# A change to a kernel

A Trainium2 kernel in raw Bass. Each change is traced through the code before it is run; then its result is given, and at the end why.

## The inputs

From the reference program:

~~~python
D_MODEL = 1024
BATCH = 1
SEQ = 512
DEPTH = 2
N_MIXERS = 2
N_A_LAYERS = (DEPTH + 1) // 2
N_B_LAYERS = DEPTH // 2
DA_HEADS = 8
DA_HEAD_DIM = 64
DA_V_DIM = 2 * DA_HEAD_DIM
Q_BLOCK = 128
REL_BUCKETS = 32
REL_MAX_EXACT = REL_BUCKETS // 2
REL_MAX_DIST = 128
SGU_CHUNK = 128
SGU_WIDTH = D_MODEL
SGU_GROUPS = 8
SGU_GROUP_DIM = SGU_WIDTH // SGU_GROUPS
D_FF = 2816
N_MOD = 9
EPS = 1e-6
NEG_INF = -1e30
DEPTH_2 = 1
N_HGRN_LAYERS = (DEPTH_2 + N_MIXERS - 1) // N_MIXERS
N_ATTN_LAYERS = (DEPTH_2 - 1 + N_MIXERS - 1) // N_MIXERS
HGRN_HEAD_DIM = 128
HGRN_HEADS = D_MODEL // HGRN_HEAD_DIM
HGRN_CHUNK = 64
ATTN_HEADS = 16
ATTN_HEAD_DIM = D_MODEL // ATTN_HEADS
DILATED_GROUPS = ((128, 1), (512, 4), (2048, 16))
N_GROUPS = len(DILATED_GROUPS)
ATTN_BLOCK = 128
MLP_HIDDEN = 4 * D_MODEL
NORM_EPS = 1e-6
_drawn_inputs = setup_inputs
def setup_inputs(seed=0):
    out = dict(first_inputs(seed))
    for name, value in second_inputs(seed + 1).items():
        if name != "x":
            out[name + "_2"] = value
    return out
def setup_inputs(seed=0):
    import zlib
    import numpy as np
    out = dict(_drawn_inputs(seed))
    spreads = {}
    factors = {'attn_q_norm': 3.355,
     'attn_k_norm': 4.014,
     'attn_lq2': 7.506,
     'attn_lk2': 5.257,
     'sgu_ln_g': 2.996,
     'sgu_ln_b': 8.0,
     'norm_mix_2': 3.493,
     'norm_mlp_2': 11.484,
     'norm_final_2': 8.091,
     'hgrn_out_norm_2': 14.789}
    for name, (base, spread) in spreads.items():
        noise = np.random.default_rng([zlib.crc32(name.encode()), seed]).standard_normal(out[name].shape)
        drawn = base * np.exp(spread * noise) if base else spread * noise
        out[name] = __import__('jax').numpy.asarray(drawn.astype(out[name].dtype))
    for name, factor in factors.items():
        out[name] = (out[name] * factor).astype(out[name].dtype)
    return out
~~~

## The kernel

This version passes the check below. Parts that the changes do not touch are left out, as marked.

~~~python
import math
from contextlib import ExitStack
import numpy as np
import concourse.bass as bass
from concourse import mybir
F32 = mybir.dt.float32
F32R = mybir.dt.float32r
I32 = mybir.dt.int32
ACT = mybir.ActivationFunctionType
ALU = mybir.AluOpType
P = 128
D = 1024
S = 512
DB = D // P
# ... lines 15 to 19 left out
TW = 256
KB = 8
# ... lines 22 to 26 left out
HS = S // 2
# ... lines 28 to 73 left out
        self.pos, self.hi, self.lo, self.dv, self.mm, self.sv = [0], [0], [0], [0], [0], [0]
# ... lines 75 to 83 left out
class Op:
    def __init__(self, kind, wg=None, wu=None, w=None, layer=0, col=0, row=0, nb=0, kb=KB, ada=0, gate=None,
                 gain=None, shift=None, last=False, pre=None, early=0, std=None):
        self.kind, self.wg, self.wu, self.w, self.layer = kind, wg, wu, w, layer
# ... lines 88 to 115 stand in the diff
            ops.append(Op("down", w="attn_w_o", layer=0, row=0, kb=8, gate=(layer, 1), last=True, early=7))
        else:
            ops.append(Op("sgu"))
# ... lines 119 to 125 stand in the diff
    ops.append(Op("hgrn"))
    ops.append(Op("down", w="hgrn_w_out_2", layer=0, row=0, kb=8, gate=None, last=True, early=6))
    ops.append(Op("norm", gain=("vec", V_NORM2 + 8), shift=None))
    for g in range(4):
        ops.append(Op("upsq", w="mlp_w1_2", layer=0, col=g * D, nb=4, std=4 if g == 0 else 0))
# ... lines 131 to 134 left out
    down, ups = None, []
    for op, then in zip(ops, ops[1:]):
        op.then = then.kind
    for op in ops:
        op.t0, op.x0, op.n0, op.h0, op.v0, op.a0, op.c0 = t, x, n, h, v, a, c
# ... lines 140 to 153 left out
        elif op.kind == "upsq":
            t += 4
            v += 8
# ... lines 157 to 162 stand in the diff
            op.down = down
            if down is not None:
                down.pre = op.pre
# ... lines 166 to 172 left out
            t += 8
            a += 8
# ... lines 175 to 180 stand in the diff
NAT_BANKS = ((0, 1, 3, 6), (4, 5, 2, 7))
def attn_unit(u):
    return u // 6, u % 6
def attn_sequence():
    seq, later, convs, count = [], {}, [], [0]
    def after(k, step):
# ... lines 187 to 257 left out
def hgrn_sequence():
    seq, later, convs, count = [], {}, [], [0]
    def after(k, step):
# ... lines 261 to 269 left out
        kind, j = HG_TILES[u // 2]
# ... lines 271 to 326 left out
def build_program(nc, ins, out):
    ops, T = make_plan()
    with ExitStack() as ctx:
        def sb(name, shape, dt=F32):
            return ctx.enter_context(nc.sbuf_tensor(name, shape, dt))
# ... lines 332 to 334 left out
        h_hi = sb("h_hi", [P, DB * S], F32R)
        h_lo = sb("h_lo", [P, DB * S], F32R)
# ... lines 337 to 354 left out
        gain = sb("gain", [P, 2, 3, DB])
        half_gate = sb("half", [P, 2, 2, DB])
        cact = sb("cact", [P, DB])
        small = sb("small", [P, 64])
# ... lines 359 to 365 stand in the diff
        neg_lam = small[:, 4:5]
        one_lb = small[:, 8:16]
# ... lines 368 to 424 left out
        t_y22, t_y12, t_r1, t_r2 = [scr[:, c:c + 1024].rearrange("p (k t) -> p k t", k=4)
# ... lines 426 to 454 left out
        x_upd = sem("x_upd")
# ... lines 456 to 469 left out
        h_lo_s = sem("h_lo_s")
# ... lines 471 to 519 left out
        t_raw = sem("t_raw")
        t_cast = sem("t_cast")
        t_ok = sem("t_ok")
# ... lines 523 to 573 left out
        def w_at(w, t, kb, c0=0, c1=TW):
# ... lines 575 to 597 left out
        def h_quarter(h, k, half):
            return h[:].rearrange("p (k t) -> p k t", t=S)[:, 4 * k:4 * k + 4, half * HS:half * HS + HS]
        block = ctx.enter_context(nc.Block())
        @block.sync
        def _(sp):
# ... lines 603 to 611 left out
            def ada_step(s):
                layer, m = ada_block(s // 8)
                kb = s % 8
                sp.wait_ge(mod_ok, 1)
                if s >= 4:
                    sp.wait_ge(ada_ch, s - 3)
                sp.dma_start(ada_raw[:, s % 4, :], ins["ada_w"][layer][kb * P:(kb + 1) * P, m * D:(m + 1) * D])\
                  .then_inc(ada_in[s % 4], 16)
# ... lines 620 to 633 left out
            def small_rows(k0, k1):
                for name, layer, grp, r0, n in rows[k0:k1]:
                    src = ins[name] if layer is None else ins[name][layer]
                    sp.dma_start(vrow[r0:r0 + n, grp, :], src.rearrange("(r n) -> r n", n=P)).then_inc(cst_in, 16)
            first_w = ins["ada_w"][0].rearrange("(k p) n -> p k n", p=P)
            def first_a(q):
                sp.dma_start(ada_a[:, 2 * q:2 * q + 2, :], first_w[:, 2 * q:2 * q + 2, TW:4 * TW]).then_inc(ada_a_in[q], 16)
            def first_b(q):
                sp.dma_start(ada_b[q], first_w[:, 2 * q:2 * q + 2, D:2 * D]).then_inc(ada_b_in[q], 16)
            sp.dma_start(c_row, ins["c"][0].rearrange("(r n) -> r n", n=P)).then_inc(c_in, 16)
            sp.dma_start(ident[:], ins["consts"][:, 0:P]).then_inc(c_in, 16)
            sp.dma_start(ada_pe, first_w[:, :, 0:TW]).then_inc(ada_pe_in, 16)
            first_a(0)
            sp.dma_start(x_nat, ins["x"][0].rearrange("(t p) d -> p t d", p=P)).then_inc(xin, 16)
# ... lines 648 to 650 left out
            sp.wait_ge(ada_dv_ok, 3)
            first_b(1)
            small_rows(0, 9)
            sp.wait_ge(ada_dv_ok, 6)
            first_b(2)
            small_rows(9, len(rows))
            sp.wait_ge(init_p, 9)
            sp.wait_ge(sq_done, 4)
            first_b(3)
            weight(0, 0, tile_src("ffn1_wg", 0, 0, KB)[:, :, 0:TW], skip_wait=True)
            sp.wait_ge(ada_pe_ok, 1)
            weight(1, 1, tile_src("ffn1_wu", 0, 0, KB)[:, :, 0:TW], skip_wait=True)
# ... lines 663 to 669 stand in the diff
                    def pair(i):
                        weight(0, op.t0 + 2 * i, wg[:, :, bass.ds(i * TW + op.col, TW)])
                        weight(1, op.t0 + 2 * i + 1, wu[:, :, bass.ds(i * TW + op.col, TW)])
                    if not first:
# ... lines 674 to 681 stand in the diff
                            pair(i + 1)
                        for s in steps[RING - 1:]:
                            ada_step(s)
                    if first:
                        sp.wait_ge(bias_sb, 2)
                        sp.dma_start(bias_rows, b_strip).then_inc(bias_d, 16)
                elif op.kind in ("down", "upsq"):
                    kb = op.kb if op.kind == "down" else KB
                    row = op.row if op.kind == "down" else 0
                    col = op.col if op.kind == "upsq" else 0
                    w = tile_src(op.w, op.layer, row, kb)
# ... lines 693 to 703 stand in the diff
                            if op.t0 == 8:
                                sp.wait_ge(bias_d, 16)
                                for hd in range(4 * i + 2 * s, 4 * i + 2 * s + 2):
                                    src = bass.AP(tensor=bias_rows.tensor, offset=hd * STRIP, ap=[[0, P], [1, STRIP]])
                                    sp.dma_start(bias_rep[hd], src).then_inc(bias_d, 16)
                elif op.kind == "attn":
                    w = tile_src("attn_w_qkv", 0, 0, KB)
                    for i in range(12):
                        if i == 2:
                            sp.wait_ge(x_upd, op.x0)
                            sp.wait_ge(bias_d, 16 * (1 + HEADS))
                            for hd in range(HEADS):
                                src = bass.AP(tensor=bias_rep.tensor, offset=hd * P * STRIP + P - 1,
                                              ap=[[STRIP - 1, P], [1, S]])
                                sp.dma_start(at_bias[:, hd, :], src).then_inc(bias_d, 16)
                        col = (i % 3) * D + (i // 3) * TW
# ... lines 720 to 731 left out
                elif op.kind == "final":
                    for tb in range(TB):
                        sp.wait_ge(fin_a, tb + 1)
                        sp.wait_ge(fin_c, tb + 1)
                        sp.dma_start(out[0, tb * P:(tb + 1) * P, :], fin_nat[:, tb, :]).then_inc(out_d, 16)
                    sp.wait_ge(out_d, 16 * TB)
        @block.gpsimd
        def _(pool):
            for t in range(n_tiles):
                if t in tiles.seven:
# ... lines 742 to 744 left out
                    for j, n, k in ((0, 0, 0), (1, 1, 0), (2, 1, 1), (5, 0, 1)):
                        pool.wait_ge(w_hi, tiles.hi[t] + j + 1)
# ... lines 747 to 907 left out
        def _(act):
# ... lines 909 to 955 left out
            def seven_act(op, t):
# ... lines 957 to 985 left out
                else:
                    conv_half(t % 2, t + 2, 0)
                    for b in range(2):
                        seven_one(op, t, b)
# ... lines 990 to 1001 stand in the diff
                        for j in range(4):
                            cast_piece(t, j)
# ... lines 1004 to 1011 left out
            def square(n, kb, x_count, pre=None, npre=0):
                act.wait_ge(x_upd, x_count)
# ... lines 1014 to 1016 left out
                if pre is not None:
                    if kb >= 2:
                        act.wait_ge(pre_ssq_done, 5 * npre + max(1, kb - 2))
                    act.activation(pre_sq[:, kb % 2, :], blk(x, kb), ACT.Square, scale=vec[:, pre + kb:pre + kb + 1])\
                       .then_inc(pre_sq_done, 1)
            def square_half(n, kb, half, x_count, pre=None, npre=0):
                cols = slice(half * HS, half * HS + HS)
                act.wait_ge(x_upd, x_count)
                act.wait_ge(ssq_done, 9 * n + kb - 2)
                act.activation(last_square(n, kb, half), blk(x, kb)[:, cols], ACT.Square).then_inc(sq_done, 1)
                if pre is not None:
                    act.wait_ge(pre_ssq_done, 5 * npre + kb - 2)
# ... lines 1029 to 1042 left out
            def h_high(op, half, kb):
                k = 8 * half + kb
                act.wait_ge(h_t, op.h0 + k + 1)
# ... lines 1046 to 1068 left out
            for tb in range(TB):
                act.activation(x[:, tb * D:(tb + 1) * D], x_nat[:, tb, :], ACT.Square,
                               accum_out=stat[:, 8 + tb:9 + tb]).then_inc(sq_done, 1 if tb < TB - 1 else 7)
            act.wait_ge(sq_done, 10)
# ... lines 1073 to 1079 stand in the diff
                    if op.kind == "final":
                        for half in range(2):
                            if half:
                                square_half(op.n0, 7, 1, late.x0 + 10)
# ... lines 1084 to 1096 left out
                    if late is None:
                        act.wait_ge(ssum_mm, 2)
                        act.activation(ps[6][:], ps[6][:], ACT.Ln, bias=eps, scale=1.0 / D).then_inc(ln_ok, 1)
# ... lines 1100 to 1103 left out
                        for kb in range(DB):
                            act.wait_ge(h_t, op.h0 + 2 * kb + 2)
# ... lines 1106 to 1140 left out
                elif op.kind == "up":
                    for i in range(0, op.nb // 2):
                        if 2 * i >= op.std:
# ... lines 1144 to 1155 stand in the diff
                        for b in range(2):
                            if 2 * i + 2 == op.std < op.nb:
                                cast_piece(op.t0 + op.std, 4 + b)
                            act.wait_ge(v_done, 2 * i + (op.v0 + b + 3))
                            act.activation(blk(a_hi_t, 2 * i + b), ps[2 + b][:], ACT.Copy).then_inc(a_hi_s, 1)
                        if 2 * i + 2 == op.std < op.nb:
# ... lines 1162 to 1176 stand in the diff
                                act.wait_ge(v_done, 4 * i + (op.v0 + m + 3))
                                act.activation(blk(a_hi_t, 4 * i + m), ps[m][:], ACT.Copy).then_inc(a_hi_s, 1)
                            conv_at(s, nxt + s, i, 2)
                elif op.kind == "down":
                    if op.last:
                        act.preload_act_table_set("natural_log_exp_and_others")
                    for t in range(3 if op.last else 4):
                        if op.early and t == 0:
                            conv(0, nxt)
                        if op.last:
                            for b in range(2):
                                square(op.n0, 2 * t + b, op.x0 + 2 * t + b + 1, op.pre, pres)
                                if op.then == "final":
# ... lines 1190 to 1195 stand in the diff
                            if op.then == "final":
                                gained(ops[-1], kb, slice(0, HS))
                elif op.kind == "attn":
                    attn_act(act, op, conv, inverse_root)
                elif op.kind == "sgu":
                    act.wait_ge(h_lo_s, op.h0)
# ... lines 1202 to 1223 left out
        def attn_dve(dve, op, link):
            def combine(n):
# ... lines 1226 to 1229 left out
                dve.scalar_tensor_tensor(s[:, 0, 0:K], s[:, 0, 0:K], st[:, 4:5], s[:, 1, 0:K],
                                         ALU.mult, ALU.add).then_inc(at_ok, 1)
# ... lines 1232 to 1266 left out
        def hgrn_dve(dve, op, link):
# ... lines 1268 to 1275 left out
            def update(j, s):
# ... lines 1277 to 1288 left out
                low = (h - 1, h) if near else (h - 1, 0)
                up = (2 * h - 1, 0) if near else (2 * h - 1, h)
# ... lines 1291 to 1314 left out
            for step in hgrn_sequence():
# ... lines 1316 to 1345 left out
                elif step[0] == "lo":
# ... lines 1347 to 1349 left out
                    hi, lo = blk(a_hi_t, hd).bitcast(F32), blk(a_lo_t, hd)
# ... lines 1351 to 1354 left out
        def _(dve):
            links = [0]
            def link(ins_):
                links[0] += 1
                ins_.then_inc(chain, 1)
                dve.wait_ge(chain, links[0])
# ... lines 1361 to 1382 left out
            def x_half(op, kb, half):
# ... lines 1384 to 1389 left out
                if op.gate:
                    ins_ = dve.scalar_tensor_tensor(xb, acc, gate_col(op, kb), xb, ALU.mult, ALU.add)
                else:
                    ins_ = dve.tensor_tensor(xb, acc, xb, ALU.add)
# ... lines 1394 to 1405 left out
            def h_low(op, half, kb):
# ... lines 1407 to 1409 left out
                if op.shift:
                    hi = blk(h_hi, kb)[:, cols].bitcast(F32)
# ... lines 1412 to 1416 left out
            def ada_step(s):
                acc, src = ada_acc[:, (s // 8) % 4, :], ada_raw[:, s % 4, :]
                kb = s % 8
                dve.wait_ge(ada_in[s % 4], 16 * (s // 4 + 1))
                if kb == 0:
                    if s >= 32:
                        dve.wait_ge(ada_red, s // 8 - 3)
                    dve.tensor_scalar(acc, src, cact[:, kb:kb + 1], None, ALU.mult).then_inc(ada_ch, 1)
                else:
                    dve.wait_ge(ada_ch, s)
                    dve.scalar_tensor_tensor(acc, src, cact[:, kb:kb + 1], acc, ALU.mult, ALU.add).then_inc(ada_ch, 1)
                if kb == 7:
                    g = s // 8
                    k = g - next(o.groups[0] for o in ops if o.groups and g in o.groups)
                    dve.wait_ge(ada_ch, s + 1)
                    if g:
                        dve.wait_ge(ada_red, g)
                    link(dve.transpose(ada_t, acc))
                    dve.tensor_reduce(ada_r[:, 32 * k:32 * k + 32], ada_t.rearrange("p (c i) -> p c i", i=32),
                                      mybir.AxisListType.X, ALU.add).then_inc(ada_red, 1)
# ... lines 1437 to 1464 left out
            def row(acc, src, kb, done):
                if kb == 0:
                    ins_ = dve.tensor_scalar(acc, src, cact[:, kb:kb + 1], None, ALU.mult)
                else:
                    dve.wait_ge(ada_dv_ok, done)
                    ins_ = dve.scalar_tensor_tensor(acc, src, cact[:, kb:kb + 1], acc, ALU.mult, ALU.add)
# ... lines 1471 to 1535 left out
            def piece_sum(t, j):
                if j == 3:
# ... lines 1538 to 1540 left out
                    ins_ = dve.tensor_tensor(quarter_bank(6), raw_quarter(t, 1, 0), raw_quarter(t, 0, 0), ALU.subtract)
                elif j == 4:
                    ins_ = dve.tensor_tensor(quarter_bank(7), raw_quarter(t, 0, 1), quarter_bank(6), ALU.subtract)
                else:
                    ins_ = dve.tensor_tensor(quarter_bank(6), raw_quarter(t, 1, 1), quarter_bank(6), ALU.subtract)
# ... lines 1546 to 1550 left out
            def row_sum(t, s, r):
# ... lines 1552 to 1554 left out
                if r == 0:
                    dve.wait_ge(st_mm, tiles.mm[t] + 6)
                    dve.tensor_tensor(bc[:], bc[:], kept, ALU.add).then_inc(st_fin, 1)
                else:
                    dve.wait_ge(blk_mm, 2 * (t + 1))
                    dve.tensor_tensor(d[:].rearrange("p (h t) -> p h t", h=2), bcast(a[:, 0:HS], [[0, 2], [1, HS]]),
                                      kept.rearrange("p (h t) -> p h t", h=2), ALU.add).then_inc(st_fin, 1)
# ... lines 1562 to 1578 left out
            def seven_dve(op, t):
# ... lines 1580 to 1597 left out
                else:
                    row_sum(t, s, 1)
                    for b in range(2):
# ... lines 1601 to 1641 stand in the diff
                    late = op.down
                    if late is None:
                        continue
# ... lines 1645 to 1676 left out
                elif op.kind == "up":
                    for i in range(0, op.nb // 2):
# ... lines 1679 to 1683 left out
                        if 2 * i >= op.std:
                            seven_dve(op, op.t0 + 2 * i)
                            seven_dve(op, op.t0 + 2 * i + 1)
                            continue
# ... lines 1688 to 1695 stand in the diff
                            piece_low(op.t0 + op.std, 3)
                            piece_sum(op.t0 + op.std, 4)
# ... lines 1698 to 1702 left out
                        if turn:
                            piece_low(op.t0 + op.std, 4)
                            piece_sum(op.t0 + op.std, 6)
                        for b in range(2):
                            dve.wait_ge(a_hi_s, 2 * i + (op.a0 + b + 1))
                            dve.tensor_tensor(blk(a_lo_t, 2 * i + b), ps[2 + b][:],
# ... lines 1709 to 1714 stand in the diff
                    for i in range(0, 2):
                        for s in range(2):
                            if 2 * i + s >= op.std:
                                seven_dve(op, op.t0 + 2 * i + s)
                                continue
                            for m in (2 * s, 2 * s + 1):
                                dve.wait_ge(act1, 4 * i + (op.v0 + m + 1))
                                dve.tensor_tensor(ps[m][:], blk(hidden, 4 * i + m), ps[m][:], ALU.mult)\
                                   .then_inc(v_done, 1)
                                dve.wait_ge(a_hi_s, 4 * i + (op.a0 + m + 1))
# ... lines 1725 to 1731 stand in the diff
                        xb = blk(x, nb)
                        acc = ps[nb if op.early and nb < 4 else 4 + nb % 2]
                        if op.gate:
                            ins_ = dve.scalar_tensor_tensor(xb, acc[:], gate_col(op, nb), xb, ALU.mult, ALU.add)
# ... lines 1736 to 1741 stand in the diff
                            piece_sum(after.t0, 4)
                        if nb == 7 and after.std == 0:
                            piece_low(after.t0, 4)
                            piece_sum(after.t0, 6)
# ... lines 1746 to 1755 left out
                elif op.kind == "sgu":
# ... lines 1757 to 1775 left out
                    for tb in range(TB):
                        v = sg_v[:, tb, :]
                        dve.tensor_scalar(v, v, stat[:, 2 * tb:2 * tb + 1], stat[:, 12 + tb:13 + tb],
                                          ALU.subtract, ALU.mult).then_inc(sg_vn, 1)
                    for g in range(8):
# ... lines 1781 to 1783 left out
                        dve.scalar_tensor_tensor(b_s, ps[4 + g // 4][:, (g % 4) * P:(g % 4 + 1) * P], sg_b[:, g:g + 1],
                                                 b_s, ALU.mult, ALU.add).then_inc(sg_t2, 1)
                    dve.wait_ge(sg_t2, 8)
                    def low(g):
                        dve.wait_ge(a_hi_s, op.a0 + g + 1)
                        dve.tensor_tensor(blk(a_lo_t, g), sq[:, g % 2, :], blk(a_hi_t, g).bitcast(F32),
                                          ALU.subtract).then_inc(a_lo_s, 1)
# ... lines 1791 to 1809 left out
        def attn_pe(pe, op, first, unit_part, v_part, w_half):
# ... lines 1811 to 1818 left out
            for step in attn_sequence():
# ... lines 1820 to 1883 left out
                elif step[0] == "wo":
                    _, s, b, k0, k1 = step
# ... lines 1886 to 1893 left out
        def hgrn_pe(pe, op, npre, first, unit_part, v_part, w_half):
            for step in hgrn_sequence():
# ... lines 1896 to 1916 left out
                elif step[0] == "lev":
# ... lines 1918 to 1931 left out
                    if 1 <= s <= LEVELS:
# ... lines 1933 to 1935 left out
                        for n in range(4):
                            k0 = n * P
# ... lines 1938 to 1940 left out
                    elif s == LEVELS + 1:
                        if j:
                            pe.wait_ge(o_root, 8 + 2 * j)
                        for n in range(4):
                            k0 = hg_at(n // 2, 2 * (n % 2))
                            mm = pe.matmul(ps[4][:, n * P:(n + 1) * P], K[:, k0:k0 + P], Q[:, k0 + P:k0 + 2 * P],
                                           start=True, stop=True)
                    elif s == LEVELS + 2:
# ... lines 1949 to 1951 left out
                        for b in range(2):
                            for c in range(2):
                                k0, q0 = hg_at(b, c), hg_at(b, 2)
# ... lines 1955 to 1981 left out
                elif step[0] == "wo":
                    _, s, b, k0, k1 = step
# ... lines 1984 to 1992 left out
        def _(pe):
# ... lines 1994 to 2002 left out
            def unit(dst, t, b, m_hi, m_lo, kbs=KB, wait_k=None, tile=None, sums=None):
# ... lines 2004 to 2009 left out
                for kb in range(kbs):
                    if tile is not None and kb % 4 == 0:
                        w_half(tile, kb // 4)
                    last = pe.matmul(dst, w_at(w_lo_t, t, kb, b * P, (b + 1) * P), blk(m_hi, kb),
# ... lines 2014 to 2017 left out
            def unit_part(dst, t, b, m_hi, m_lo, k0, k1, kbs, tile=None):
# ... lines 2019 to 2026 left out
                for kb in range(k0, k1):
                    last = pe.matmul(dst, w_at(w_lo_t, t, kb, b * P, (b + 1) * P), blk(m_hi, kb),
                                     start=False, stop=kb == kbs - 1)
                return last
            def seven_tile(t, s, ready, clear):
                a, bc, d = seven_banks(s)
                low, high = slice(0, HS), slice(HS, S)
                pe.wait_ge(st_fin, 2 * tiles.sv[t] - 2 * (t - 1 in tiles.seven))
                for j in range(PIECES):
                    if j in (0, 1, 2, 5):
                        pe.wait_ge(w_lo, tiles.lo[t] + (2, 3, 4, 0, 0, 5)[j])
                    else:
                        pe.wait_ge(st_dv, tiles.dv[t] + SUMS[j] + 1)
                    if j < 3:
                        clear(j)
                    elif j == 3:
                        pe.wait_ge(st_snap, 4 * tiles.sv[t] + 1)
                    elif j == 4:
                        pe.wait_ge(st_snap, 4 * tiles.sv[t] + 2)
                    elif j == 6:
                        pe.wait_ge(st_snap, 4 * tiles.sv[t] + 4)
                    if j == 1 and ready:
                        pe.wait_ge(t_ok, ready)
                    dst = (a[:, low], bc[:, high], d[:, low], a[:, low], bc[:, high], bc[:, low], a[:, low])[j]
                    turned_ = {1: 0, 3: 1, 6: 2, 2: 3}
                    if j in turned_:
                        m_hi = [t_hi_t[:, turned_[j], kb] for kb in range(4)]
                        m_lo = [t_lo_t[:, turned_[j], kb] for kb in range(4)]
                    else:
                        k0, cols = {0: (0, low), 4: (4, high), 5: (4, low)}[j]
                        m_hi = [blk(h_hi, k0 + kb)[:, cols] for kb in range(4)]
                        m_lo = [blk(h_lo, k0 + kb)[:, cols] for kb in range(4)]
                    w_h, w_l = piece(w_hi_q, t, j), piece(w_lo_q, t, j)
                    for kb in range(4):
                        pe.matmul(dst, w_h[:, kb], m_hi[kb], start=j < 3 and kb == 0, stop=False, skip_group_check=True)
                        pe.matmul(dst, w_h[:, kb], m_lo[kb], start=False, stop=False, skip_group_check=True)
                    for kb in range(4):
                        mm = pe.matmul(dst, w_l[:, kb], m_hi[kb], start=False, stop=kb == 3, skip_group_check=True)
                    if j < 6:
                        mm.then_inc(st_mm, 1)
                    else:
                        mm.then_inc(blk_mm, 2)
            def v_part(dst, t, tb, tile=None):
                for kb in range(KB):
# ... lines 2071 to 2075 left out
                    last = pe.matmul(dst, h_lo[:, tok], w_at(w_hi_t, t, kb), start=False, stop=kb == KB - 1)
                return last
            def nat_unit(t, half_, banks, tile=None):
                for tb in (2 * half_, 2 * half_ + 1):
                    for kb in range(KB):
# ... lines 2081 to 2086 left out
                        last = pe.matmul(dst, h_lo[:, tok], w_at(w_hi_t, t, kb), start=False, stop=kb == KB - 1)
# ... lines 2088 to 2174 left out
            def start_units(op):
                w_half(op.t0, 0)
                for kb in range(KB):
# ... lines 2178 to 2180 left out
                    for b in range(2):
                        c0, c1 = b * P, (b + 1) * P
                        pe.matmul(ps[b][:], w_at(w_hi_t, 0, kb, c0, c1), blk(h_hi, kb), start=kb == 0, stop=False)
                        pe.matmul(ps[b][:], w_at(w_lo_t, 0, kb, c0, c1), blk(h_hi, kb), start=False, stop=False)
                    pe.wait_ge(h_lo_s, 2 * kb + 2)
# ... lines 2186 to 2211 left out
            for grp, (c0, n) in enumerate(((0, 72), (128, 72), (V_LN, V_COLS - V_LN))):
                mm = pe.transpose(ps[1][:, c0:c0 + n], vrow[0:n, grp, :], ident[0:n, 0:n])
# ... lines 2214 to 2220 stand in the diff
                    npre += op.pre is not None
                elif op.kind == "up":
                    prior, last_up = last_up, op
                    for i in range(0, op.nb // 2):
                        if 2 * i >= op.std:
                            for s in range(2):
                                def clear(j):
# ... lines 2228 to 2232 left out
                                    elif i == 0:
                                        if j:
                                            pe.wait_ge(x_upd, op.x0 + j - 2)
                                    elif j == 0:
# ... lines 2237 to 2245 stand in the diff
                            pe.wait_ge(small_in, 16 * 10)
                            pe.matmul(ps[6][0:HEADS, :], b_table, b_onehot[:, 0:S], start=True, stop=True)
                            pe.matmul(ps[5][0:HEADS, 0:P], b_table, b_onehot[:, S:STRIP], start=True, stop=True)\
# ... lines 2249 to 2251 left out
                        for s in range(2):
                            t = op.t0 + 2 * i + s
                            if norm.pre and i == 0 and s == 1 and op.col == 0:
                                pe.wait_ge(pre_root, npre)
# ... lines 2256 to 2263 left out
                            for b in range(2):
# ... lines 2265 to 2267 left out
                                    pe.wait_ge(a_lo_s, 2 * i + (op.a0 + b - 1))
                                unit(ps[2 * s + b][:], t, b, h_hi, h_lo, tile=None if b else t,
# ... lines 2270 to 2277 stand in the diff
                            if 2 * i + s >= op.std:
                                def clear(j):
# ... lines 2280 to 2282 left out
                                        pe.wait_ge(a_lo_s, op.a0 + 4 * i + j - 2)
                                    elif i == 0:
# ... lines 2285 to 2291 stand in the diff
                                pe.wait_ge(v_done, op.v0)
                                first_units(op, norm, npre - 1)
# ... lines 2294 to 2297 left out
                elif op.kind == "down":
                    a0 = op_operand(op)
                    for i in range(0, 2):
                        for s in range(2):
                            t = op.t0 + 2 * i + s
                            if op.last and i == s == 1:
                                w_half(t, 1)
                                for b in range(2):
                                    pe.wait_ge(x_upd, op.x0 + 5 + b)
# ... lines 2307 to 2327 left out
                            if i == s == 0:
                                w_half(t, 0)
                                for b in range(2):
                                    if t - 1 in tiles.seven:
                                        if last_up.kind == "up":
                                            pe.wait_ge(act1, last_up.v0 + last_up.nb - 1 + b)
# ... lines 2334 to 2421 left out
~~~

## The check

Each version is built for the chip and then run in the instruction-level simulator with its race detector on. The run must end, and the outputs must be finite and agree with the reference within bounds. A version can fail by a data race, a semaphore race, a deadlock, NaN or inf, wrong values, a read of memory that it has not written, or a refusal by the build. The simulator fills memory that was never written with NaN and refuses most reads of bytes that still belong to an earlier tile. The race detector takes semaphore waits and drains, with what follows from them, as order. Queue order serves between TensorE's matmuls and transposes, except in the row-tile case below; on another engine it does not order a compute instruction's write after an earlier compute instruction's read, whatever the distance. It also counts as data races, when nothing orders them, two engines on one PSUM bank and 32-partition quadrant, reads included; two matmuls from different row tiles of one tiling mode into one bank and quadrant; and two Pool instructions in which different Q7 cores both read or both write the same 16 partitions, the cores being counted from each operand's start partition. A wait on an engine's compute instruction covers its earlier compute instructions. Most reads of SBUF or PSUM bytes last written under another tensor's name are refused, padding included.

## Change 1, to the kernel above

~~~diff
--- before.py
+++ after.py
@@ -88,28 +88,36 @@
         self.col, self.row, self.nb, self.kb, self.ada = col, row, nb, kb, ada
         self.gate, self.gain, self.shift, self.last, self.pre = gate, gain, shift, last, pre
         self.early, self.then, self.groups, self.std = early, None, None, std
+        self.stage, self.turns = 0, False
 def ada_block(g):
     return (0, 2 + g) if g < 7 else (1, g - 7)
 def ada_steps(op, i):
     pairs = op.nb // 2
     return range(op.c0 + op.ada * i // pairs, op.c0 + op.ada * (i + 1) // pairs)
+def down_steps(op, nb):
+    per = 2 if op.last else 1
+    return range(op.c0 + min(op.ada, per * nb), op.c0 + min(op.ada, per * nb + per))
 def make_plan():
     ops = []
-    def ffn(layer, which, gate, ada, std=(8, 8, 6)):
+    def ffn(layer, which, gate, ada, std=(8, 8, 6), down_ada=0):
         k0 = 0
         for g, nb in enumerate((8, 8, 6)):
             ops.append(Op("up", wg=f"{which}_wg", wu=f"{which}_wu", layer=layer, col=k0, nb=nb,
                           ada=ada[g], std=std[g]))
             if ada[g]:
                 ops.append(Op("adafin"))
-            ops.append(Op("down", w=f"{which}_wd", layer=layer, row=k0, kb=nb, gate=(layer, gate), last=g == 2))
+            ops.append(Op("down", w=f"{which}_wd", layer=layer, row=k0, kb=nb, gate=(layer, gate), last=g == 2,
+                          ada=down_ada))
             k0 += nb * P
     def norm(layer, i):
         ops.append(Op("norm", gain=("gain", layer, i), shift=(layer, i),
                       pre=V_LN + 48 if layer == 1 and i == 0 else None))
     for layer in range(2):
         norm(layer, 0)
-        ffn(layer, "ffn1", 0, (20, 16, 12))
+        if layer == 0:
+            ffn(layer, "ffn1", 0, (24, 24, 16), down_ada=8)
+        else:
+            ffn(layer, "ffn1", 0, (16, 0, 0), (8, 0, 0))
         norm(layer, 1)
         if layer == 0:
             ops.append(Op("attn"))
@@ -119,7 +127,7 @@
             ops.append(Op("down", w="sgu_w_out", layer=0, row=0, kb=8, gate=(layer, 1), last=True))
         norm(layer, 2)
         if layer == 0:
-            ffn(layer, "ffn2", 2, (8, 16, 8))
+            ffn(layer, "ffn2", 2, (24, 0, 0), (8, 0, 0))
         else:
             ffn(layer, "ffn2", 2, (0, 0, 0), (4, 0, 0))
     ops.append(Op("norm", gain=("vec", V_NORM2), shift=None, pre=V_LN + 56))
@@ -157,6 +165,7 @@
             a += 8
         elif op.kind == "down":
             t += 4
+            c += op.ada
             x += 10 if op.last else 8
             down = op
         elif op.kind in ("norm", "final"):
@@ -175,6 +184,13 @@
         elif op.kind == "hgrn":
             t += 16
             a += 8
+    stage = 0
+    for before, op in zip([None] + ops, ops):
+        if op.kind in ("up", "upsq") and op.std < op.nb:
+            if op.std or ops[ops.index(op) - 2].std:
+                stage += 1
+                before.turns = not op.std
+            op.stage = stage
     return ops, t
 RING = 4
 AT_WO_EARLY = 6
@@ -359,7 +375,7 @@
         eps_ones = sb("eps_ones", [P, P])
         eps_sq = sb("eps_sq", [P, 1])
         fold = sb("fold", [P, 32])
-        ada_r = sb("ada_r", [P, 3 * 32])
+        ada_r = sb("ada_r", [P, 4 * 32])
         eps = small[:, 0:1]
         qk_gain = small[:, 1:3]
         sub_gain = small[:, 3:4]
@@ -663,7 +679,9 @@
             sp.dma_start(blk64[:], ins["consts"][:, P:2 * P]).then_inc(pat_in, 16)
             sp.dma_start(fold[:], ins["consts"][:, C_FOLD:C_FOLD + 32]).then_inc(pat_in, 16)
             for op in ops:
-                if op.kind == "up":
+                if op.kind == "norm":
+                    norm_x0 = op.x0
+                elif op.kind == "up":
                     wg = tile_src(op.wg, op.layer, 0, KB)
                     wu = tile_src(op.wu, op.layer, 0, KB)
                     first = op.t0 == 0
@@ -674,8 +692,8 @@
                         pair(0)
                     for i in range(op.nb // 2):
                         steps = ada_steps(op, i) if op.ada else ()
-                        if op.ada and op.wg == "ffn2_wg" and op.col == i == 0:
-                            sp.wait_ge(x_upd, op.x0)
+                        if op.ada and op.col == i == 0 and not first:
+                            sp.wait_ge(x_upd, norm_x0)
                         for s in steps[:RING - 1]:
                             ada_step(s)
                         if i + 1 < op.nb // 2:
@@ -693,11 +711,15 @@
                     for i in range(0, 2):
                         for s in range(2):
                             weight(s, op.t0 + 2 * i + s, w[:, :, bass.ds(i * 2 * TW + (col + s * TW), TW)], kb)
+                            if op.ada:
+                                for nb in (4 * i + 2 * s, 4 * i + 2 * s + 1):
+                                    for step in down_steps(op, nb):
+                                        ada_step(step)
                             if op.t0 == mask_t0 and s == 1:
                                 if i == 0:
                                     sp.wait_ge(sg_go, 8)
                                     sp.wait_ge(ada_red, 16)
-                                    sp.wait_ge(t_ok, 4)
+                                    sp.wait_ge(t_ok, 12)
                                 c0, c1 = (0, 4 * S) if i == 0 else (4 * S, LEVELS * S)
                                 sp.dma_start(scr[:, 8192 + c0:8192 + c1], ins["consts"][:, C_MASK + c0:C_MASK + c1])\
                                   .then_inc(mix_d, 16)
@@ -990,12 +1012,9 @@
                     for b in range(2):
                         seven_two(op, t, b)
                     conv_half(t % 2, t + 2, 1)
-            def cast_t(n):
-                act.wait_ge(t_raw, t_stage[0] + n + 1)
+            def cast_t(stage, n):
+                act.wait_ge(t_raw, 4 * (stage - 1) + n + 1)
                 act.copy(t_hi_t[:, n], (t_r1, t_r2, t_y12, t_r1)[n]).then_inc(t_cast, 1)
-                if n == 3:
-                    t_stage[0] += 4
-            t_stage = [0]
             def conv(slot, t):
                 if t in tiles.seven:
                     if t - 1 not in tiles.seven:
@@ -1073,7 +1092,7 @@
             for kb in range(DB):
                 x_block(kb)
             pres = 0
-            for op in ops:
+            for op, after in zip(ops, ops[1:] + [None]):
                 nxt = op.t0 + 2
                 if op.kind in ("norm", "final"):
                     late = op.down
@@ -1144,12 +1163,10 @@
                             seven_act(op, op.t0 + 2 * i)
                             seven_act(op, op.t0 + 2 * i + 1)
                             continue
-                        if i == 1 and 0 < op.std < op.nb:
-                            cast_t(3)
                         conv_at(0, nxt, i, 2)
                         if i == 0 and 0 < op.std < op.nb:
                             for n in range(3):
-                                cast_t(n)
+                                cast_t(op.stage, n)
                         for b in range(2):
                             act.wait_ge(blk_mm, 4 * i + (2 * (op.t0 + 1) + b + 1))
                             act.activation(blk(hidden, 4 + (2 * i + b) % 4), ps[b][:], ACT.Silu).then_inc(act1, 1)
@@ -1162,15 +1179,14 @@
                             cast_piece(op.t0 + op.std, 6)
                         else:
                             conv_at(1, nxt + 1, i, 2)
+                        if i == 0 and 0 < op.std < op.nb:
+                            cast_t(op.stage, 3)
                 elif op.kind == "upsq":
                     for i in range(0, 2):
                         for s in range(2):
                             if 2 * i + s >= op.std:
                                 seven_act(op, op.t0 + 2 * i + s)
                                 continue
-                            if i == 1:
-                                for n in (0, 1, 2) if s == 0 else (3,):
-                                    cast_t(n)
                             for m in (2 * s, 2 * s + 1):
                                 act.wait_ge(blk_mm, 4 * i + (2 * op.t0 + m + 1))
                                 act.activation(blk(hidden, 4 * i + m), ps[m][:], ACT.Relu).then_inc(act1, 1)
@@ -1190,6 +1206,9 @@
                                     gained(ops[-1], 2 * t + b, slice(0, S))
                         if not (op.early and t == 0):
                             conv(t % 2, nxt + t)
+                        if op.turns:
+                            for n in {1: (0, 1, 2), 2: (3,)}.get(t, ()):
+                                cast_t(after.stage, n)
                     if op.last:
                         for kb in (6, 7):
                             square_half(op.n0, kb, 0, op.x0 + kb + 1, op.pre, pres)
@@ -1601,41 +1620,36 @@
                         seven_mul(op, t, b)
                     for b in range(2):
                         seven_low(op, t, b)
-            def t_step(op, n):
-                def plus(dst, a, b, op_):
-                    return dve.tensor_tensor(dst, a, b, op_)
-                def both(k, half):
-                    return h_quarter(h_hi.bitcast(F32), k, half), h_quarter(h_lo.bitcast(F32), k, half)
+            def t_op(stage, k):
+                seen = 4 * (stage - 1)
+                hi = [h_quarter(h_hi.bitcast(F32), k2, half) for k2, half in ((1, 1), (0, 1), (0, 0), (1, 0))]
+                lo = [h_quarter(h_lo.bitcast(F32), k2, half) for k2, half in ((1, 1), (0, 1), (0, 0), (1, 0))]
                 def low(i, raw):
-                    dve.wait_ge(t_cast, t_stage[0] + i + 1)
+                    dve.wait_ge(t_cast, seen + i + 1)
                     dve.tensor_tensor(t_lo_t[:, i], raw, t_hi_t[:, i].bitcast(F32), ALU.subtract).then_inc(t_ok, 1)
-                if n == 0:
-                    dve.wait_ge(h_lo_s, op.h0)
-                    hi, lo = both(1, 1)
-                    link(plus(t_y22, hi, lo, ALU.add))
-                    hi, lo = both(0, 1)
-                    link(plus(t_y12, hi, lo, ALU.add))
-                    hi, lo = both(0, 0)
-                    link(plus(t_r1, t_y12, hi, ALU.subtract))
-                elif n == 1:
-                    hi, lo = both(0, 0)
-                    plus(t_r1, t_r1, lo, ALU.subtract).then_inc(t_raw, 1)
-                    dve.wait_ge(t_raw, t_stage[0] + 1)
-                    plus(t_r2, t_y22, t_r1, ALU.subtract).then_inc(t_raw, 1)
-                    plus(t_y12, t_y22, t_y12, ALU.subtract).then_inc(t_raw, 1)
-                elif n == 2:
-                    hi, lo = both(1, 0)
+                if k == 0:
+                    link(dve.tensor_tensor(t_y22, hi[0], lo[0], ALU.add))
+                elif k == 1:
+                    link(dve.tensor_tensor(t_y12, hi[1], lo[1], ALU.add))
+                elif k == 2:
+                    link(dve.tensor_tensor(t_r1, t_y12, hi[2], ALU.subtract))
+                elif k == 3:
+                    dve.tensor_tensor(t_r1, t_r1, lo[2], ALU.subtract).then_inc(t_raw, 1)
+                elif k == 4:
+                    dve.wait_ge(t_raw, seen + 1)
+                    dve.tensor_tensor(t_r2, t_y22, t_r1, ALU.subtract).then_inc(t_raw, 1)
+                elif k == 5:
+                    dve.tensor_tensor(t_y12, t_y22, t_y12, ALU.subtract).then_inc(t_raw, 1)
+                elif k == 6:
                     low(0, t_r1)
-                    dve.wait_ge(t_raw, t_stage[0] + 2)
-                    dve.wait_ge(t_ok, t_stage[0] + 1)
-                    link(plus(t_r1, hi, t_r2, ALU.subtract))
-                    plus(t_r1, t_r1, lo, ALU.add).then_inc(t_raw, 1)
+                elif k == 7:
+                    dve.wait_ge(t_raw, seen + 2)
+                    dve.wait_ge(t_ok, seen + 1)
+                    link(dve.tensor_tensor(t_r1, hi[3], t_r2, ALU.subtract))
+                elif k == 8:
+                    dve.tensor_tensor(t_r1, t_r1, lo[3], ALU.add).then_inc(t_raw, 1)
                 else:
-                    low(1, t_r2)
-                    low(2, t_y12)
-                    low(3, t_r1)
-                    t_stage[0] += 4
-            t_stage = [0]
+                    low(k - 8, (t_r2, t_y12, t_r1)[k - 9])
             pres, pre_norm = 0, None
             for op, after in zip(ops, ops[1:] + [None]):
                 if op.kind == "norm":
@@ -1688,8 +1702,9 @@
                         for s in ada_steps(op, i) if op.ada else ():
                             ada_step(s)
                         if 0 < op.std < op.nb:
-                            for n in (0, 1, 2) if i == 0 else (3,):
-                                t_step(op, n)
+                            dve.wait_ge(h_lo_s, op.h0)
+                            for k in range(6) if i == 0 else (9, 10, 11):
+                                t_op(op.stage, k)
                         turn = 2 * i + 2 == op.std < op.nb
                         if turn:
                             piece_sum(op.t0 + op.std, 3)
@@ -1709,6 +1724,9 @@
                                               blk(a_hi_t, 2 * i + b).bitcast(F32), ALU.subtract).then_inc(a_lo_s, 1)
                         if turn:
                             piece_low(op.t0 + op.std, 6)
+                        elif 0 < op.std < op.nb:
+                            for k in (6, 7, 8):
+                                t_op(op.stage, k)
                         if pre_norm and op.t0 == pre_norm.t0:
                             scale_x(pre_norm, range(3 * i, min(3 * i + 3, DB)))
                 elif op.kind == "upsq":
@@ -1725,7 +1743,6 @@
                                 dve.tensor_tensor(blk(a_lo_t, 4 * i + m), ps[m][:],
                                                   blk(a_hi_t, 4 * i + m).bitcast(F32), ALU.subtract)\
                                    .then_inc(a_lo_s, 1)
-                            t_step(op, 2 * i + s)
                 elif op.kind == "down":
                     for nb in range(6 if op.last else DB):
                         dve.wait_ge(blk_mm, 2 * op.t0 + nb + 1)
@@ -1736,6 +1753,13 @@
                         else:
                             ins_ = dve.tensor_tensor(xb, acc[:], xb, ALU.add)
                         ins_.then_inc(x_upd, 1)
+                        for step in down_steps(op, nb) if op.ada else ():
+                            ada_step(step)
+                        if op.turns:
+                            if nb == 0:
+                                dve.wait_ge(h_lo_s, op.h0)
+                            for k in ((0, 1), (2, 3), (4, 5), (6, 7, 8), (9, 10), (11,), (), ())[nb]:
+                                t_op(after.stage, k)
                         if nb == 5 and after.std == 0:
                             piece_sum(after.t0, 3)
                             piece_low(after.t0, 3)
@@ -2214,7 +2238,7 @@
             mm.then_inc(init_p, 1)
             pe.wait_ge(ada_dv_ok, 2 * KB)
             first_sums(ada_b_acc, 8, 8).then_inc(ada_mm, 1)
-            norm, npre, t_stage, last_up = None, 0, 0, None
+            norm, npre, last_up = None, 0, None
             for op in ops:
                 if op.kind == "norm":
                     norm = op
@@ -2237,9 +2261,7 @@
                                         pe.wait_ge(act1, op.v0 + 2 * i - 1)
                                     else:
                                         pe.wait_ge(act1, op.v0 + 2 * i + j - 2)
-                                if op.std == 2 * i + s:
-                                    t_stage += 4 * (op.std > 0)
-                                seven_tile(op.t0 + 2 * i + s, s, t_stage, clear)
+                                seven_tile(op.t0 + 2 * i + s, s, 4 * op.stage, clear)
                             continue
                         if op.t0 == 0 and i == 1:
                             pe.wait_ge(pat_in, 16 * 2)
@@ -2270,8 +2292,6 @@
                                      sums=op if op.ada and s == b == 1 and i == op.nb // 2 - 1 else None)
                 elif op.kind == "upsq":
                     last_up = op
-                    if op.col == D:
-                        t_stage += 4
                     for i in range(0, 2):
                         for s in range(2):
                             t = op.t0 + 2 * i + s
@@ -2285,7 +2305,7 @@
                                         pe.wait_ge(x_upd, op.x0 + j - 2)
                                     else:
                                         pe.wait_ge(a_lo_s, op.a0 + j)
-                                seven_tile(t, s, t_stage, clear)
+                                seven_tile(t, s, 4 * op.stage, clear)
                                 continue
                             if i == s == 0 and op.col == 0:
                                 w_half(t, 0)
~~~

### Trace

1. The hunks, in order.
 - `Op` gains `stage` and `turns`. `down_steps` is new.
 - `ffn` takes `down_ada`. The ada counts and `std` tuples change: L0 ffn1 (24,24,16) plus 8 per down; L0 ffn2 (24,0,0), std (8,0,0); L1 ffn1 (16,0,0), std (8,0,0).
 - The plan adds `c += op.ada` for downs and a loop that numbers stages.
 - `ada_r` grows from 96 to 128 columns.
 - SP: waits `x_upd` for `norm_x0`, issues ada steps in downs, and the mask DMA waits `t_ok` 12 instead of 4.
 - ACT: `cast_t(stage, n)` is moved and is also called in downs with `turns`.
 - DVE: `t_step` becomes `t_op(stage, k)`, in `up` or in a down with `turns`; its calls in `upsq` go.
 - PE: `t_stage` is replaced by `4 * op.stage`.

2. Do the ada steps still total 16 groups? L0 ffn1 gives 64 + 3*8 = 88. L0 ffn2 brings 112, and L1 ffn1 128. 128/8 = 16, which matches `ada_red, 16`. `down_steps` in a last down gives nb 0..3 two steps each and nb 4, 5 none, so 8. In other downs nb 0..7 get one each. SP and DVE use the same ranges in the same order.

3. Does `ada_r` have room? The groups between two adafins are 0-2, 3-6, 7-9, 10-13, 14-15. The most is four, k = 0..3, ending at column 128. It fits. The assignment of `op.groups` is left out. Group 10 finishes in the last down of L0 ffn1 and its `ada_r` column block must live through attention; `ada_r` is its own `sb` tensor.

4. Are the groups ready in time? `ada_block` puts L0 m=2 at g=0 (ready after up0). L0 m=3..8 is g 1..6, ready after up1. L1 m=0..2 is g 7..9, ready after up2. L1 m=3..6 is g 10..13, ready in L0 ffn2, and m=7,8 is g 14,15, ready in L1 ffn1, before norm(1,2). In time.

5. Can SP and DVE block each other on the ring? SP issues step s after `ada_ch >= s-3`. In a non-last down, SP at tile s=0, i=0 issues steps c0, c0+1 and DVE consumes them after nb 0 and 1. Within the ring of 4 these need only earlier steps consumed. Step c0+4 (at i=1) needs `ada_ch >= c0+1`, so step c0 consumed after nb 0, which needs only the down's first tile, already issued. No cycle here. `norm_x0` avoids waiting on x updates made later inside the up by `scale_x`.

6. Now the stage loop, run by hand. It visits an `up` or `upsq` with `op.std < op.nb` and raises `stage` only `if op.std or ops[ops.index(op) - 2].std`. The list for L0 ffn2 is built by `ops.append(Op("up"...))`, then `if ada[g]: ops.append(Op("adafin"))`, then the down: up0 (std 8), adafin, down0, up1 (std 0), down1, up2 (std 0).
 - up0: 8 < 8 is false and it is skipped.
 - up1: std 0. Index minus 2 is the adafin, because down0 lies at minus 1. `Op("adafin")` takes the default `std=None`. So `0 or None` is false: stage stays 0 and `before.turns` stays False.
 - up2: index minus 2 is up1, std 0, so no rise. Its stage is 0.

7. L1 ffn1 has ada (16,0,0), so an adafin again stands between up0 and down0. Its up1 and up2 also get stage 0, with no `turns`.

8. L1 ffn2 has ada (0,0,0), std (4,0,0): up0, down0, up1, down1, up2. up0: 4 < 8 and std 4 gives stage 1. up1: index minus 2 is up0, std 4, which gives stage 2 and down0 `turns` True. up2 sees up1's 0 and keeps stage 2. The upsq list has g=0 std 4 = nb, skipped; g=1 sees it at minus 2 and takes stage 3, after hgrn. Could the left-out plan lines give an adafin a nonzero std? Nothing printed does so, and the constructor prints `self.std = std`.

9. What does stage 0 do in L0 ffn2 up1? `2 * i >= op.std` holds with std 0, so PE runs `seven_tile(..., 4 * op.stage, clear)` with ready = 0, and `if j == 1 and ready` skips the wait. Pieces 1, 2, 3, 6 then read `t_hi_t` and `t_lo_t`. Their only printed writers are `cast_t` and `low` in `t_op`, called in an up only if `0 < op.std < op.nb` (false for 8 and 0) or in a down with `turns` (false). The operands there were not made for this norm. Whether those bytes hold older data (a region shared with other uses) or were never written depends on left-out declarations. The values of layer 0 are spoiled either way.

10. The counts of `t_ok`: each stage performs `low(0..3)`, four increments. L1 ffn2 up0 gives 4 (k=6 in i=0, k=9..11 in i=1). down0 with `turns` (k=6, 9, 10, 11) gives 8. Next is stage 3 in the down before upsq g=1, giving 12.

11. Which instruction needs 12? SP at `op.t0 == mask_t0`: `sp.wait_ge(t_ok, 12)` before the mask DMA to `scr[:, 8192...]`. `mask_t0` itself is left out. The old wait was `t_ok` 4, and the old kernel's first turned stage lay in L1 ffn2 (the only `up` ffn with std below nb), so this place is no earlier than that. `C_MASK` with `LEVELS` is for hgrn, which `hgrn_pe` walks by levels, and hgrn is appended before the mlp upsqs. So the mask is loaded before hgrn.

12. At that place `t_ok` can reach only 8. The increments 9..12 come from the down preceding upsq g=1, whose weights SP issues only after passing this wait. SP is one instruction stream, so later `weight` calls never go out; PE and DVE wait for tiles, and SP waits for DVE. That is a cycle on every schedule.

13. Does a stop come before it? Step 9's read would be refused if the bytes of `t_hi_t` had never been written. The scratch `t_y22..t_r1` are views of `scr`, and the former `ffn2_wg` wait suggests that ada and attention buffers share space with such scratch. Old finite data is then likely, and it would show only when outputs are compared. The ada DMA of L1 ffn1 waits `norm_x0`, which lies behind the PE reads through the downs, so that reuse is ordered.

14. Weighing: the adafin at index minus 2 removes two stages from the numbering, and the extra one in L1 ffn2 restores only one. The certain stop is SP waiting for `t_ok` 12 when 8 is the most obtainable. Next likely is the read of unwritten turned operands, then wrong values. The forecast is a deadlock.

Verdict before the run: it deadlocks (chance of passing: 4 in 100).

### Result

The version read memory that it had not written, or went out of bounds.

~~~text
RuntimeError: Attempt to read data for sbuf tensor t_hi_t_49 (id: 15) accessed memory that's potentially conflicting with
  - scr (line 347, 
~~~

## Trying a fix

Steps 6, 7 and 9 found this: unnumbered stages let PE read `t_hi_t_49`, whose bytes last belonged to `scr`; the message is cut after line 347. The stage of an up with std 0 must follow a wholly standard previous up, as step 8's extra one shows. `cast_t` 3 likely deadlocks behind `conv`, so it moves earlier.

~~~diff
--- before.py
+++ after.py
@@ -185,11 +185,13 @@
             t += 16
             a += 8
-    stage = 0
+    stage, prior = 0, None
     for before, op in zip([None] + ops, ops):
-        if op.kind in ("up", "upsq") and op.std < op.nb:
-            if op.std or ops[ops.index(op) - 2].std:
-                stage += 1
-                before.turns = not op.std
-            op.stage = stage
+        if op.kind in ("up", "upsq"):
+            if op.std < op.nb:
+                if op.std or prior.std == prior.nb:
+                    stage += 1
+                    before.turns = not op.std
+                op.stage = stage
+            prior = op
     return ops, t
 RING = 4
@@ -1208,5 +1210,5 @@
                             conv(t % 2, nxt + t)
                         if op.turns:
-                            for n in {1: (0, 1, 2), 2: (3,)}.get(t, ()):
+                            for n in {1: (0, 1, 2, 3)}.get(t, ()):
                                 cast_t(after.stage, n)
                     if op.last:
~~~

Stages become 1, 2, 3 for the three ffns and 4 for `upsq`, so `t_ok` reaches 12 before the mask load. `cast_t` 3 needs only the sum of `nb == 3`, while `conv` of the first seven tile likely waits for `piece_sum` 3, which follows `t_op` 11. The main risk is the newly active turning in layer 0 and L1 ffn1: its scratch lies in `scr`, whose other uses are left out, and a race there could have been hidden. Chance of passing: 72 in 100.

The patched version passed the check.

The run confirms that the read is gone and that the patched version ends with right values; it was not run on a chip. The patch cures the fault: the missing operands are now made. Moving `cast_t` 3 was not tested alone, and its deadlock is a guess at what `cast_piece` waits for. It adds an order: ACT now waits for `t_raw` of DVE's nb 3 before it starts `conv` at `t` 2.

## Why change 1 failed

The check's rule decides: most reads of bytes last written under another tensor's name are refused, and the matmul's read of `t_hi_t` here was one. Before the change, `ffn2` of layer 0 had the default std (8, 8, 6), equal to nb, so it held no seven tile. Of the ffns only L1 `ffn2` did, and its first up, std 4, made the turned operands itself through `t_step`. A chip would be harmed: the code shows matmuls fed with leftover data, hence wrong values.

The trace in hindsight. Steps 6 to 9 reached the cause. Step 13 then dismissed it: "Old finite data is then likely, and it would show only when outputs are compared." It overlooked that the check also refuses bytes last written under another tensor's name. The read stands in layer 0, long before the mask wait of steps 11 and 12. Step 14 was therefore false to call that wait the certain stop and to rank the read behind it, and the verdict of a deadlock followed from that.

The shortage in step 12 follows if `mask_t0` lies before the second upsq: stages in L1 `ffn2` give `t_ok` 8, not 12 (not run). The patched version reaches 12 with three stages, so it lacks that fault.

No step visited the order of `cast_t` and `conv` in a down with `turns`. At `t` 2 ACT runs `conv` on tile `after.t0`, a seven tile, before `cast_t(after.stage, 3)`. DVE's `t_op` 11 at nb 5 needs that cast and precedes `piece_sum(after.t0, 3)`. If `cast_piece` waits for that sum, as is likely, both stop (not run). The patched version casts all four at `t` 1.

To carry over. When a plan pass finds a related op by a fixed list offset, write out the list for every configuration, optional ops included. Where a missed stage leaves a read of bytes last written under another tensor's name, treat that read as refused at its first use, ahead of any later wait that cannot be met.
